# A change to a kernel

A Trainium2 kernel in Tile for eight cores. Each change is traced through the code before it is run; then its result is given, and at the end why.

## The inputs

From the reference program:

~~~python
D_MODEL = 1024
BATCH = 1
SEQ = 2048
DEPTH = 1
CTX_LEN = 256
GRID_W = 64
HEAD_SIZE = 64
N_HEADS_A = 16
WIDTH_A = N_HEADS_A * HEAD_SIZE
WIDTH_B = D_MODEL
CONV_K = 31
LORA_W = 64
LORA_A = 64
RWKV_COLS = 3 * WIDTH_A + 2 * LORA_W + 2 * LORA_A
IN_COLS = RWKV_COLS + WIDTH_A + 2 * WIDTH_B + WIDTH_B + 2 * D_MODEL
MOD_COLS = 3 * D_MODEL
NORM_EPS = 1e-6
LNX_EPS = 64e-5
LN_EPS = 1e-5
kernel_name = 'bidir_rwkv7_conformer_hybrid_dit'
_first_inputs = setup_float32
_narrow_inputs = setup_float32
~~~

The reference program's inputs, by name, type and shape, before any split over the cores:

~~~text
x: bfloat16 [1, 2048, 1024]
c: bfloat16 [1, 1024]
ctx: bfloat16 [1, 256, 1024]
c_ctx: bfloat16 [1024]
norm_w: bfloat16 [1, 1024]
w_mod: bfloat16 [1, 1024, 3072]
b_mod: bfloat16 [1, 3072]
w_in: bfloat16 [1, 1024, 9472]
mu_shift: bfloat16 [1, 3328]
w0: bfloat16 [1, 2, 1024]
w2: bfloat16 [1, 2, 64, 1024]
a0: bfloat16 [1, 2, 1024]
a2: bfloat16 [1, 2, 64, 1024]
k_k: bfloat16 [1, 1024]
k_a: bfloat16 [1, 1024]
r_k: bfloat16 [1, 16, 64]
lnx_w: bfloat16 [1, 1024]
lnx_b: bfloat16 [1, 1024]
conv_w: bfloat16 [1, 31, 1024]
conv_b: bfloat16 [1, 1024]
cln_w: bfloat16 [1, 1024]
cln_b: bfloat16 [1, 1024]
w_proj_a: bfloat16 [1, 1024, 1024]
w_proj_b: bfloat16 [1, 1024, 1024]
w_out: bfloat16 [1, 1024, 1024]
final_norm_w: bfloat16 [1024]
~~~

## The kernel

This version passes the check below. Parts that the changes do not touch are left out, as marked.

~~~python
from contextlib import ExitStack
import concourse.bass as bass
from concourse import mybir
dt = mybir.dt
AF = mybir.ActivationFunctionType
ALU = mybir.AluOpType
B16, F32, I32 = dt.bfloat16, dt.float32, dt.int32
SH = ("core_a", "core_b", "hbm")
EC = 0.6065306597126334
GROUPS = [list(range(8))]
RW = 3072
GA, U0, G0, GB, MA, MB = 3328, 4352, 5376, 6400, 7424, 8448
def input_shard_spec():
    return {
        "ctx": (None, SH, None),
        "w_mod": (None, None, SH), "b_mod": (None, SH),
        "w0": (None, None, SH), "a0": (None, None, SH),
        "w2": (None, None, None, SH), "a2": (None, None, None, SH),
        "k_k": (None, SH), "k_a": (None, SH), "r_k": (None, SH, None),
        "lnx_w": (None, SH), "lnx_b": (None, SH),
        "conv_w": (None, None, SH), "conv_b": (None, SH),
    }
def kernel(tc, ins, outs):
    nc = tc.nc
    V, S, P, PE, SP = nc.vector, nc.scalar, nc.gpsimd, nc.tensor, nc.sync
    pid = nc.partition_id()
    HS = [slice(0, 64), slice(64, 128)]
    es = ExitStack()
    with es:
        per = es.enter_context(tc.sbuf_pool(name="per", bufs=1))
# ... lines 31 to 33 left out
        def psm(shape=(128, 512), d=F32):
            return mm.tile(list(shape), d, name="psm", tag="mm")
        def pss(shape=(128, 512), d=F32):
            return sc.tile(list(shape), d, name="pss", tag="sc")
        def newton(pool, x, shape, tag):
            y = pool.tile(shape, F32, name="nwy", tag=tag[0] if isinstance(tag, tuple) else tag + "y")
            t = pool.tile(shape, F32, name="nwt", tag=tag[1] if isinstance(tag, tuple) else tag + "t")
            V.tensor_scalar(out=y[:].bitcast(I32), in0=x.bitcast(I32), scalar1=-0.5, scalar2=1597463007.0, op0=ALU.mult, op1=ALU.add)
            for _ in range(2):
                V.tensor_tensor(out=t[:], in0=y[:], in1=y[:], op=ALU.mult)
                V.scalar_tensor_tensor(out=t[:], in0=t[:], scalar=-0.5, in1=x, op0=ALU.mult, op1=ALU.mult)
                V.scalar_tensor_tensor(out=y[:], in0=t[:], scalar=1.5, in1=y[:], op0=ALU.add, op1=ALU.mult)
            return y
        RS = tc.sbuf_pool(name="rs", bufs=1, side="right")
        rs_ = RS.__enter__()
        A = tc.sbuf_pool(name="pa", bufs=1)
        pa = A.__enter__()
        row = lambda ap: ap.rearrange("(r c) -> r c", c=128)
        xo = pa.tile([128, 2, 1024], B16, name="xo")
        toff = (pid * 128 + 512, (pid * 128 + 1536) % 2048)
# ... lines 54 to 56 left out
        v0 = pa.tile([24, 128], B16, name="v0")
        S.dma_start(out=v0[0:8, :], in_=row(ins["c"][0]))
        S.dma_start(out=v0[8:16, :], in_=row(ins["c_ctx"][:]))
        S.dma_start(out=v0[16:24, :], in_=row(ins["norm_w"][0]))
        co = pa.tile([32, 1024], B16, name="co")
        S.dma_start(out=co[:], in_=ins["ctx"][0])
        ident = per.tile([128, 128], B16, name="ident")
        P.memset(ident[:], 0.0)
        P.affine_select(out=ident[:], in_=ident[:], compare_op=ALU.not_equal, fill=1.0, base=0, pattern=[[-1, 128]], channel_multiplier=1)
        wm = pa.tile([128, 8, 384], B16, name="wm")
        SP.dma_start(out=wm[:], in_=ins["w_mod"][0].rearrange("(k p) c -> p k c", p=128))
        bmt = pa.tile([128, 384], B16, name="bmt")
        V.memset(bmt[:], 0.0)
        SP.dma_start(out=bmt[0:1, :], in_=ins["b_mod"][:, :])
        wlow = pa.tile([128, 8, 256], B16, name="wlow")
        SP.dma_start(out=wlow[:], in_=ins["w_in"][0, :, RW:RW + 256].rearrange("(k p) c -> p k c", p=128))
        wh = pa.tile([128, 6, 8, 128], B16, name="wh")
        for j, off in ((1, 1024), (0, 0), (2, 2048), (3, G0), (4, U0), (5, GA)):
            SP.dma_start(out=wh[:, j], in_=ins["w_in"][0, :, bass.ds(pid * 128 + off, 128)].rearrange("(k p) c -> p k c", p=128))
        vr = pa.tile([84, 128], B16, name="vr")
        P.dma_start(out=vr[0:8, :], in_=row(ins["norm_w"][0]))
        P.dma_start(out=vr[8:16, :], in_=row(ins["cln_w"][0]))
        P.dma_start(out=vr[16:24, :], in_=row(ins["cln_b"][0]))
        P.dma_start(out=vr[24:26, :], in_=ins["a0"][0])
        for r, n in ((26, "k_k"), (27, "k_a"), (29, "lnx_w"), (30, "lnx_b"), (31, "conv_b")):
            P.dma_start(out=vr[r:r + 1, :], in_=row(ins[n][0]))
        P.dma_start(out=vr[28:29, :], in_=row(ins["r_k"][0].rearrange("h c -> (h c)")))
        for j in range(3):
            SP.dma_start(out=vr[32 + j:33 + j, :], in_=ins["mu_shift"][:, bass.ds(pid * 128 + 1024 * j, 128)])
        P.dma_start(out=vr[35:37, :], in_=row(ins["mu_shift"][0, RW:RW + 256]))
        P.dma_start(out=vr[37:68, :], in_=ins["conv_w"][0])
        P.dma_start(out=vr[68:76, :], in_=row(ins["c"][0]))
        P.dma_start(out=vr[76:84, :], in_=row(ins["c_ctx"][:]))
        w2p = per.tile([128, 2, 128], B16, name="w2p")
        a2p = per.tile([128, 2, 128], B16, name="a2p")
        w0t = per.tile([128, 256], B16, name="w0t")
        V.memset(w2p[:], 0.0)
        V.memset(a2p[:], 0.0)
        V.memset(w0t[:], 0.0)
        for d in range(2):
            P.dma_start(out=w2p[HS[d], d, :], in_=ins["w2"][0, d])
            P.dma_start(out=a2p[HS[d], d, :], in_=ins["a2"][0, d])
        P.dma_start(out=w0t[0:1, :], in_=ins["w0"][0].rearrange("d c -> (d c)").unsqueeze(0))
        one = pa.tile([128, 128], B16, name="one")
        V.memset(one[:], 1.0)
        payx = [pa.tile([128, 8, 128], B16, name=f"payx{b}") for b in range(2)]
        payc = pa.tile([128, 8, 32], B16, name="payc")
        def own(i):
            src, n, dst = ((xo[:, 0, :], 128, payx[0]), (xo[:, 1, :], 128, payx[1]), (co[:], 32, payc))[i]
            ssq = pa.tile([128, 1], F32, name=f"ssq{i}")
            junk = pa.tile([128, 1024], B16, name="junk", tag="junk", bufs=2)
# ... lines 108 to 110 left out
            xs = pa.tile([128, 1024], B16, name=f"xs{i}")
# ... lines 112 to 120 left out
        v0t = pa.tile([128, 24], F32, name="v0t")
        V.tensor_copy(out=v0t[:], in_=v0p[:])
        nw = v0t[:, 16:24]
        cth = pa.tile([128, 16], F32, name="cth")
        S.activation(out=cth[:], in_=v0t[:, 0:16], func=AF.Tanh, scale=0.5)
        csil = pa.tile([128, 8, 2], B16, name="csil")
        csf = pa.tile([128, 16], F32, name="csf")
        V.scalar_tensor_tensor(out=csf[:], in0=cth[:], scalar=1.0, in1=v0t[:, 0:16], op0=ALU.add, op1=ALU.mult)
        V.tensor_scalar(out=csil[:].rearrange("p k w -> p w k"), in0=csf[:].rearrange("p (w k) -> p w k", w=2), scalar1=0.5, scalar2=None, op0=ALU.mult)
# ... lines 130 to 134 left out
        modl = pa.tile([128, 6], F32, name="modl")
        V.tensor_copy(out=modl[:], in_=mps[:])
        own(2)
        own(1)
        moda = per.tile([128, 8, 6], F32, name="moda")
        hc = pa.tile([128, 8, 8, 32], B16, name="hc")
        hx = [pa.tile([128, 8, 8, 128], B16, name=f"hx{b}") for b in range(2)]
        with tc.collective(replica_groups=GROUPS, shared_outs=[hx[0][:], moda[:], hc[:], hx[1][:]], sems=4) as cc:
            send = lambda o, i, r, pat: cc.remote_dma_broadcast_einops(o[:], i[:], remote_sem=cc.sems[r], repeat=pat)
            incs = [send(hx[0], payx[0], 0, "R p k t -> S p k R t"), send(moda, modl, 1, "R p f -> S p R f"),
                    send(hc, payc, 2, "R p k t -> S p k R t"), send(hx[1], payx[1], 3, "R p k t -> S p k R t")]
            for i, t in enumerate((hx[0], moda, hc, hx[1])):
                cc.wait_inc(cc.sems[i], incs[i], acquire=[t[:]])
        tri = {}
        for nm, step, op in (("Us", 1, ALU.is_gt), ("Ui", 1, ALU.is_ge), ("Ls", -1, ALU.is_gt), ("Li", -1, ALU.is_ge)):
            t = pa.tile([128, 128], B16, name="tri" + nm)
            P.affine_select(out=t[:], in_=one[:], compare_op=op, fill=0.0, base=0, pattern=[[step, 128]], channel_multiplier=-step)
            tri[nm] = t
        mA = [per.tile([128, 128], B16, name=f"mA{d}") for d in range(2)]
        mN = [per.tile([128, 64], B16, name=f"mN{d}") for d in range(2)]
        TI = [per.tile([128, 128], B16, name=f"TI{d}") for d in range(2)]
        TS = [per.tile([128, 128], B16, name=f"TS{d}") for d in range(2)]
        I1 = per.tile([128, 64], B16, name="I1")
        I2 = per.tile([128, 64], F32, name="I2")
        NI2 = per.tile([128, 512], B16, name="NI2")
        J1 = per.tile([128, 128], B16, name="J1")
        J2 = per.tile([128, 2], B16, name="J2")
        CM = per.tile([128, 128], B16, name="CM")
        for t in TI + TS + [J1, J2]:
            V.memset(t[:], 0.0)
        for h in range(2):
# ... lines 166 to 170 left out
            for d, (i, s) in enumerate((("Ui", "Us"), ("Li", "Ls"))):
                V.tensor_copy(out=TI[d][hs, hs], in_=tri[i][hs, hs])
                V.tensor_copy(out=TS[d][hs, hs], in_=tri[s][hs, hs])
            V.tensor_copy(out=I1[hs, :], in_=ident[hs, hs])
            V.tensor_scalar(out=I2[hs, :], in0=ident[hs, hs], scalar1=2.0, scalar2=None, op0=ALU.mult)
            V.tensor_scalar(out=NI2[hs, :].rearrange("p (c t) -> p c t", t=64), in0=ident[hs, hs].unsqueeze(1).to_broadcast([64, 8, 64]), scalar1=-2.0, scalar2=None, op0=ALU.mult)
            V.memset(J1[hs, hs], 1.0)
            V.memset(J2[hs, h:h + 1], 1.0)
        V.scalar_tensor_tensor(out=CM[:], in0=J1[:], scalar=-1.0 / 64, in1=ident[:], op0=ALU.mult, op1=ALU.add)
        ON = per.tile([128, 128], B16, name="ON")
        V.memset(ON[:], 1.0 / 1024)
        orow = per.tile([128, 128], B16, name="orow")
        V.memset(orow[:], 0.0)
        V.memset(orow[0:1, :], 1.0)
        vps = pss([128, 84], B16)
        PE.transpose(vps[:], vr[:], ident[0:84, 0:84])
        vec = per.tile([128, 84], F32, name="vec")
        V.tensor_copy(out=vec[:], in_=vps[:])
        clw, clb = vec[:, 8:16], vec[:, 16:24]
        mu = vec[:, 32:37]
        omu = per.tile([128, 5], F32, name="omu")
        V.tensor_scalar(out=omu[:], in0=mu, scalar1=-1.0, scalar2=1.0, op0=ALU.mult, op1=ALU.add)
        dv = per.tile([128, 8], F32, name="dv")
        V.tensor_scalar(out=dv[:, 0:2], in0=vec[:, 24:26], scalar1=0.5, scalar2=None, op0=ALU.mult)
        V.tensor_scalar(out=dv[:, 2:3], in0=vec[:, 27:28], scalar1=0.5, scalar2=None, op0=ALU.mult)
        V.tensor_scalar(out=dv[:, 3:4], in0=vec[:, 27:28], scalar1=-0.5, scalar2=1.0, op0=ALU.mult, op1=ALU.add)
        V.tensor_scalar(out=dv[:, 4:5], in0=vec[:, 26:27], scalar1=-1.0, scalar2=None, op0=ALU.mult)
        V.tensor_scalar(out=dv[:, 5:6], in0=vec[:, 29:30], scalar1=0.5, scalar2=None, op0=ALU.mult)
        cw = per.tile([128, 31], F32, name="cw")
        V.tensor_scalar(out=cw[:], in0=vec[:, 37:68], scalar1=0.5, scalar2=None, op0=ALU.mult)
        Jrk = per.tile([128, 128], B16, name="Jrk")
        V.tensor_scalar(out=Jrk[:], in0=J1[:], scalar1=vec[:, 28:29], scalar2=None, op0=ALU.mult)
        mod = moda[:].rearrange("p r (j w) -> p (r j) w", w=2)
        msc = per.tile([128, 2, 8], F32, name="msc")
        for w in range(2):
            V.scalar_tensor_tensor(out=msc[:, w, :], in0=mod[:, 8:16, w], scalar=1.0, in1=nw, op0=ALU.add, op1=ALU.mult)
        hown = per.tile([128, 8, 288], B16, name="hown")
        def modulate(eng, out, in_, k, w):
            if eng is S:
                S.activation(out=out, in_=in_, func=AF.Identity, scale=msc[:, w, k:k + 1], bias=mod[:, k, w:w + 1])
            else:
                eng.tensor_scalar(out=out, in0=in_, scalar1=msc[:, w, k:k + 1], scalar2=mod[:, k, w:w + 1], op0=ALU.mult, op1=ALU.add)
        for k in range(8):
            modulate(V, hown[:, k, 256:288], payc[:, k, :], k, 1)
            for b in range(2):
                modulate(V, hown[:, k, 128 * b:128 * b + 128], payx[b][:, k, :], k, 0)
        for k in range(8):
            t = hc[:, k].rearrange("p r t -> p (r t)")
            modulate((V, V, V, P, V, S, V, S)[k], t, t, k, 1)
        lowp = pa.tile([128, 2, 288], B16, name="lowp")
        for j in range(2):
            lp = psm([128, 288])
            for k in range(8):
                PE.matmul(lp[:], lhsT=wlow[:, k, 128 * j:128 * j + 128], rhs=hown[:, k, :], start=(k == 0), stop=(k == 7))
            V.tensor_copy(out=lowp[:, j, :], in_=lp[:])
        hl = pa.tile([128, 2, 8, 288], B16, name="hl")
        with tc.collective(replica_groups=GROUPS, shared_outs=[hl[:]], sems=1) as cc:
            (r,) = cc.sems
            inc = cc.remote_dma_broadcast_einops(hl[:], lowp[:], remote_sem=r, repeat="R p k t -> S p k R t")
            cc.wait_inc(r, inc, acquire=[hl[:]])
        for b in range(2):
            for k in range(8):
                t = hx[b][:, k].rearrange("p r t -> p (r t)")
                modulate((V, V, S, V, P, V, S, V)[k], t, t, k, 0)
        WHERE = {0: (1, 4), 1: (0, 0), 2: (0, 4), 3: (1, 0)}
        XPN, XSN = 34 * 66 + 260, 32 * 66 + 256
        XPs = [pa.tile([128, XPN], B16, name=f"XP{i}") for i in range(2)]
        for t in XPs:
            V.memset(t[:], 0.0)
        def project(j, evac):
            pc = psm([128, 256])
            for k in range(8):
                PE.matmul(pc[:], lhsT=wh[:, j, k, :], rhs=hc[:, k].rearrange("p r t -> p (r t)"), start=(k == 0), stop=(k == 7))
            evac(-1, pc)
            project_x(j, evac)
        def project_x(j, evac):
            for g in (1, 2, 3, 0):
                px = psm()
                b, r0 = WHERE[g]
                rhs = hx[b][:, :, r0:r0 + 4, :]
                for k in range(8):
                    PE.matmul(px[:], lhsT=wh[:, j, k, :], rhs=rhs[:, k].rearrange("p r t -> p (r t)"), start=(k == 0), stop=(k == 7))
                evac(g, px)
        def shift_mix(XP, j, out):
            XS = pa.tile([128, XSN], B16, name="XS", tag="XS", bufs=2)
# ... lines 256 to 271 left out
        lw0 = pa.tile([128, 2304], B16, name="lw0")
        tw = rs_.tile([128, 2304], B16, name="tw")
        lw1 = rs_.tile([128, 2304], B16, name="lw1")
        rt = per.tile([128, 2304], B16, name="rt")
        kt_ = rs_.tile([128, 2304], B16, name="kt_")
        vt_ = per.tile([128, 2304], B16, name="vt_")
        c0 = 34 * 66 + 2
        def fill(XP):
            def evac(g, ps):
                if g < 0:
                    S.copy(out=XP[:, c0:c0 + 256], in_=ps[:])
                else:
                    o = XP[:, 66 * (1 + 8 * g):66 * (9 + 8 * g)].rearrange("p (r c) -> p r c", c=66)[:, :, 0:64]
                    S.copy(out=o, in_=ps[:].rearrange("p (r c) -> p r c", c=64))
            return evac
        for j, out in ((0, lw0), (1, lw1)):
            XP = XPs[j]
# ... lines 289 to 295 left out
        S.activation(out=tw[:], in_=lw0[:], func=AF.Tanh)
# ... lines 297 to 299 left out
        ksq = pa.tile([128, 2304], B16, name="ksq")
        nkk = rs_.tile([128, 2304], B16, name="nkk")
        S.activation(out=ksq[:], in_=kt_[:], func=AF.Square, scale=vec[:, 26:27])
# ... lines 303 to 305 left out
        ksf = pa.tile([128, 36], F32, name="ksf")
        V.tensor_scalar(out=ksf[:], in0=kss[:], scalar1=1e-24, scalar2=None, op0=ALU.max)
        kinv = newton(pa, ksf[:], [128, 36], "n1")
        kib = pa.tile([128, 36, 64], B16, name="kib")
        V.tensor_copy(out=kib[:], in_=kinv[:].unsqueeze(2).to_broadcast([128, 36, 64]))
        V.tensor_scalar(out=nkk[:], in0=kt_[:], scalar1=dv[:, 4:5], scalar2=None, op0=ALU.mult)
        for g in range(5):
            t0, nb = (0, 2) if g == 0 else (256 + 512 * (g - 1), 4)
            bp = pss([128, 128 * nb])
            for i in range(nb):
                tb = t0 // 128 + i
                PE.matmul(bp[:, 128 * i:128 * i + 128], lhsT=kib[:, 2 * tb:2 * tb + 2, :].rearrange("p a b -> p (a b)"), rhs=ident[:], start=True, stop=True)
            V.tensor_tensor(out=nkk[:, t0:t0 + 128 * nb], in0=nkk[:, t0:t0 + 128 * nb], in1=bp[:], op=ALU.mult)
        sga = per.tile([128, 2048], B16, name="sga")
        tg = pa.tile([128, 2048], B16, name="tg")
        zp = per.tile([128, 2048 + 32], B16, name="zp")
        V.memset(zp[:], 0.0)
        def ev_g(g, ps):
            S.activation(out=tg[:, 512 * g:512 * g + 512], in_=ps[:], func=AF.Tanh, scale=0.5)
        def ev_u(g, ps):
            V.scalar_tensor_tensor(out=zp[:, 15 + 512 * g:15 + 512 * g + 512], in0=tg[:, 512 * g:512 * g + 512], scalar=1.0, in1=ps[:], op0=ALU.add, op1=ALU.mult)
        def ev_ga(g, ps):
            t = pa.tile([128, 512], B16, name="tga", tag="tga", bufs=2)
            S.activation(out=t[:], in_=ps[:], func=AF.Tanh, scale=0.5)
            V.scalar_tensor_tensor(out=sga[:, 512 * g:512 * g + 512], in0=t[:], scalar=1.0, in1=ps[:], op0=ALU.add, op1=ALU.mult)
        project_x(3, ev_g)
        project_x(4, ev_u)
        project_x(5, ev_ga)
        A.__exit__(None, None, None)
        pb = es.enter_context(tc.sbuf_pool(name="pb", bufs=1, reuse_waits="tile"))
        R_ = tc.sbuf_pool(name="tr", bufs=1, side="right")
        tr = R_.__enter__()
        Y0 = pb.tile([128, 32, 64], B16, name="Y0")
        vt = pb.tile([128, 36, 64], B16, name="vt")
        Gt = pb.tile([128, 2, 36], F32, name="Gt")
        P1 = pb.tile([128, 2048], B16, name="P1")
        proc = [list(range(36)), [3, 2, 1, 0] + list(range(35, 3, -1))]
        carry = [None, None]
        def batch(d, c0_, nch, lane):
# ... lines 345 to 347 left out
            T = lambda nm, shape, dd=B16: tr.tile(shape, dd, name=nm, tag=f"{al.get(nm, nm)}_{lane}")
# ... lines 349 to 389 left out
            AR = T("AR", [128, nch, 2, 64])
# ... lines 391 to 447 left out
            P.tensor_tensor(out=At[:], in0=bc(I1[:]), in1=Ab[:, :, 0:64], op=ALU.subtract)
            P.tensor_tensor(out=Am[:], in0=bc(I1[:]), in1=Nm[:], op=ALU.subtract)
            yield
            for it in range(5):
                pe_ = pss([128, nch, 64])
                rhs = At if it % 2 == 0 else Am
                fold = it % 2 == 1
                if fold:
                    for hs in HS:
                        PE.matmul(pe_[hs, :, :].rearrange("p c t -> p (c t)"), lhsT=ident[hs, hs], rhs=NI2[hs, 0:n], start=True, stop=False)
                for c in range(nch):
                    for hs in HS:
                        PE.matmul(pe_[hs, c, :], lhsT=X[hs, c, :], rhs=rhs[hs, c, :], start=not fold, stop=not fold or c == nch - 1)
                E_ = T(f"E{it % 2}", [128, nch, 64])
                if it % 2 == 0:
                    V.tensor_tensor(out=E_[:], in0=bc(I2[:]), in1=pe_[:], op=ALU.subtract)
                else:
                    S.activation(out=E_[:], in_=pe_[:], func=AF.Copy, scale=-1.0)
                yield
                px2 = pss([128, nch, 64])
                for c in range(nch):
                    for hs in HS:
                        PE.matmul(px2[hs, c, :], lhsT=X[hs, c, :], rhs=E_[hs, c, :], start=True, stop=True)
                X = T(f"X{it % 2}", [128, nch, 64])
                if it % 2 == 0:
                    S.copy(out=X[:], in_=px2[:])
                else:
                    V.tensor_copy(out=X[:], in_=px2[:])
                yield
            pv = pss([128, nch, 64])
            for c in range(nch):
                for hs in HS:
                    PE.matmul(pv[hs, c, :], lhsT=Ak[hs, c, 0:64], rhs=vt[hs, c0_ + c, :], start=True, stop=True)
            S.copy(out=RWt[:, :, 0:64], in_=pv[:])
            yield
            XT = T("XT", [128, nch, 128])
# ... lines 484 to 515 left out
            for i, c in enumerate(order):
# ... lines 517 to 522 left out
                else:
                    carry[d] = pb.tile([128, 64], B16, name=f"car{d}", tag=f"car{d}", bufs=2)
# ... lines 525 to 527 left out
                else:
                    cp = chp.tile([128, 64], F32, name="cp", tag="cp")
# ... lines 530 to 547 left out
        bft = lambda shape, nm, bufs=1, tag=None, dd=B16: pb.tile(shape, dd, name=nm, tag=tag or nm, bufs=bufs)
        tmb = pb.tile([128, 3, 8, 256], B16, name="tmb")
        fnw = pb.tile([128, 1024], B16, name="fnw")
        gr = pb.tile([128, 1024], F32, name="gr")
        wpo = pb.tile([128, 8, 1024], B16, name="wpo")
        W = {}
        def wpiece(src, q):
            t = bft([128, 8, 256], "tpw", 4)
            SP.dma_start(out=t[:], in_=src[:, 256 * q:256 * q + 256].rearrange("(k p) c -> p k c", p=128))
            return t
        def filler():
            dg = bft([128, 32, 128], "dg")
            for i in range(31):
                V.tensor_scalar(out=dg[:, i, :], in0=ident[:], scalar1=cw[:, i:i + 1], scalar2=None, op0=ALU.mult)
            yield
            zc = bft([128, 8, 2, 128], "zc", tag="yb")
            for g in range(4):
                cp = psm()
                for i in range(31):
                    PE.matmul(cp[:], lhsT=dg[:, i, :], rhs=zp[:, 512 * g + i:512 * g + i + 512], start=(i == 0), stop=(i == 30))
                    if i % 6 == 5:
                        yield
                b, r0 = WHERE[g]
                S.activation(out=zc[:, r0:r0 + 4, b, :], in_=cp[:].rearrange("p (s t) -> p s t", t=128), func=AF.Identity, bias=vec[:, 31:32])
            za = bft([128, 8, 2, 128], "za")
            with tc.collective(replica_groups=GROUPS, shared_outs=[za[:]], sems=1) as cc:
                (r,) = cc.sems
                inc = cc.remote_dma_broadcast_einops(za[:], zc[:], remote_sem=r, rearrange="R p S b t -> S p R b t")
                cc.wait_inc(r, inc, acquire=[za[:]])
            SP.dma_start(out=fnw[:], in_=ins["final_norm_w"][:].partition_broadcast(128))
            SP.dma_start(out=wpo[:], in_=ins["w_out"][0].rearrange("(k p) c -> p k c", p=128))
            for wi, off in enumerate((GB, MA, MB)):
                for q in range(4):
                    tw_ = wpiece(ins["w_in"][0, :, off:off + 1024], q)
                    ps = psm([128, 2, 256])
                    for m in range(2):
                        for k in range(8):
                            PE.matmul(ps[:, m, :], lhsT=tw_[:, k, 128 * m:128 * m + 128], rhs=hown[:, k, 0:256], start=(k == 0), stop=(k == 7))
                        yield
                    o = tmb[:, wi, 2 * q:2 * q + 2, :]
                    S.activation(out=o, in_=ps[:], func=AF.Tanh, scale=0.5)
                    if wi == 0:
                        V.scalar_tensor_tensor(out=o, in0=o, scalar=1.0, in1=ps[:], op0=ALU.add, op1=ALU.mult)
            zf = za[:].rearrange("p r b t -> p r (b t)")
            mp = psm([128, 256])
            for k in range(8):
                PE.matmul(mp[:], lhsT=ON[:], rhs=zf[:, k, :], start=(k == 0), stop=(k == 7))
            zm = bft([128, 256], "zm", tag="z0")
            S.copy(out=zm[:], in_=mp[:])
            zmb = zm[:].unsqueeze(1).to_broadcast([128, 8, 256])
            V.tensor_tensor(out=zf, in0=zf, in1=zmb, op=ALU.subtract)
            yield
            yb = bft([128, 8, 256], "yb")
            S.activation(out=yb[:], in_=zf, func=AF.Square)
            yield
            vp_ = psm([128, 256])
            for k in range(8):
                PE.matmul(vp_[:], lhsT=ON[:], rhs=yb[:, k, :], start=(k == 0), stop=(k == 7))
            zv = bft([128, 256], "zv", tag="P2", dd=F32)
            V.tensor_scalar(out=zv[:], in0=vp_[:], scalar1=1e-5, scalar2=None, op0=ALU.add)
            zr = newton(pb, zv[:], [128, 256], ("yc", "rb"))
            zrb = bft([128, 256], "zrb", tag="z0")
            V.tensor_copy(out=zrb[:], in_=zr[:])
            yield
            V.tensor_tensor(out=zf, in0=zf, in1=zrb[:].unsqueeze(1).to_broadcast([128, 8, 256]), op=ALU.mult)
            for k in range(8):
                V.tensor_scalar(out=zf[:, k, :], in0=zf[:, k, :], scalar1=clw[:, k:k + 1], scalar2=clb[:, k:k + 1], op0=ALU.mult, op1=ALU.add)
            yield
            S.activation(out=yb[:], in_=zf, func=AF.Tanh, scale=0.5)
            V.scalar_tensor_tensor(out=yb[:], in0=yb[:], scalar=1.0, in1=zf, op0=ALU.add, op1=ALU.mult)
            P.tensor_tensor(out=yb[:], in0=yb[:], in1=tmb[:, 0], op=ALU.mult)
            yield
            gh, gl = bft([128, 8], "gh"), bft([128, 8], "gl")
            V.tensor_scalar(out=gh[:], in0=mod[:, 16:24, 0], scalar1=0.5, scalar2=None, op0=ALU.mult)
            V.scalar_tensor_tensor(out=gl[:], in0=mod[:, 16:24, 0], scalar=0.5, in1=gh[:], op0=ALU.mult, op1=ALU.subtract)
            for q in range(2):
                gp = psm()
# ... lines 625 to 629 left out
            for q in range(4):
# ... lines 631 to 638 left out
                V.tensor_tensor(out=o, in0=o, in1=ps[:], op=ALU.mult)
        def readout(g, ya):
            t0, r0 = 512 * g, WHERE[g][1]
            P2 = bft([128, 512], "P2")
# ... lines 643 to 665 left out
        def finish(hb, ya):
# ... lines 667 to 670 left out
            with tc.collective(replica_groups=GROUPS, shared_outs=[yr[:]], sems=1) as cc:
                (r,) = cc.sems
                inc = cc.remote_dma_broadcast_einops(yr[:], ya[:], remote_sem=r, rearrange="R p S t -> S p R t")
                cc.wait_inc(r, inc, acquire=[yr[:]])
            yield
            mg = bft([128, 8, 128], "mg")
# ... lines 677 to 686 left out
            for q in range(2):
                sl = slice(512 * q, 512 * q + 512)
                ps = psm()
                for k in range(8):
                    PE.matmul(ps[:], lhsT=mg[:, k, :], rhs=wpo[:, k, sl], start=(k == 0), stop=(k == 7))
                yield
                V.tensor_tensor(out=oo[:, sl], in0=gr[:, sl], in1=ps[:], op=ALU.mult)
                V.tensor_tensor(out=oo[:, sl], in0=oo[:, sl], in1=xr[:, sl], op=ALU.add)
            jk = bft([128, 1024], "jk", tag="yr")
            s1 = bft([128, 1], "s1", dd=F32)
            S.activation(out=jk[:], in_=oo[:], func=AF.Square, accum_out=s1[:])
# ... lines 698 to 705 left out
            with tc.collective(replica_groups=GROUPS, shared_outs=[t[:] for t in of], sems=3) as cc:
                incs = [cc.remote_dma_broadcast_einops(of[q][:], fin[q][:], remote_sem=cc.sems[q], repeat="R p c -> S p R c") for q in range(3)]
                for q in range(3):
                    cc.wait_inc(cc.sems[q], incs[q], acquire=[of[q][:]])
            for q, (o, w, _) in enumerate(parts):
                for (t0, r0, nr) in (((512, 0, 8),) if hb == 0 else ((1536, 0, 4), (0, 4, 4))):
                    SP.dma_start(out=outs[0][0, t0:t0 + 128 * nr, o:o + w].rearrange("(r p) c -> p r c", p=128), in_=of[q][:, r0:r0 + nr, :])
            yield
        done = set()
        def aux():
            yield from filler()
            ya = bft([128, 8, 128], "ya")
            for g in (2, 1):
                while not {(0, g), (1, g)} <= done:
                    yield
                yield from readout(g, ya)
            yield from finish(0, ya)
        def lane_run(lane, d, c0_, nch):
            yield from batch(d, c0_, nch, lane)
            done.add((d, (c0_ - 4) // 8))
        todo = [(0, 0, 4), (1, 0, 4), (0, 4, 8), (1, 28, 8), (0, 12, 8), (1, 20, 8), (0, 20, 8), (1, 12, 8), (0, 28, 8), (1, 4, 8)]
        NL, STAG, FSTART, FRATE = 3, 10, 6, 0.75
        live = [None] * NL
        fill = aux()
        tick = acc = 0
        def step(gen):
            try:
                next(gen)
                return gen
            except StopIteration:
                return None
# ... lines 737 to 759 left out
~~~

## The check

Each version is built for the chip and then run in the instruction-level simulator with its race detector on. The run must end, and the outputs must be finite and agree with the reference within bounds. A version can fail by a data race, a semaphore race, a deadlock, NaN or inf, wrong values, a read of memory that it has not written, or a refusal by the build. The simulator fills memory that was never written with NaN and refuses most reads of bytes that still belong to an earlier tile. Tile gives a tile its slot at its first write; tiles of one tag take their slots in the order in which the code first writes them, while other ready work may be reordered; a deadlock over slots is found when the kernel is built. The race detector takes semaphore waits and drains, with what follows from them, as order. Queue order serves between TensorE's matmuls and transposes, except in the row-tile case below; on another engine it does not order a compute instruction's write after an earlier compute instruction's read, whatever the distance. It also counts as data races, when nothing orders them, two engines on one PSUM bank and 32-partition quadrant, reads included; two matmuls from different row tiles of one tiling mode into one bank and quadrant; and two Pool instructions in which different Q7 cores both read or both write the same 16 partitions, the cores being counted from each operand's start partition. A wait on an engine's compute instruction covers its earlier compute instructions. Most reads of SBUF or PSUM bytes last written under another tensor's name are refused, padding included.

## Change 1, to the kernel above

~~~diff
--- before.py
+++ after.py
@@ -44,6 +44,7 @@
                 V.scalar_tensor_tensor(out=t[:], in0=t[:], scalar=-0.5, in1=x, op0=ALU.mult, op1=ALU.mult)
                 V.scalar_tensor_tensor(out=y[:], in0=t[:], scalar=1.5, in1=y[:], op0=ALU.add, op1=ALU.mult)
             return y
+        dpool = es.enter_context(tc.tile_pool(name="dp", bufs=1, space=bass.MemoryType.DRAM))
         RS = tc.sbuf_pool(name="rs", bufs=1, side="right")
         rs_ = RS.__enter__()
         A = tc.sbuf_pool(name="pa", bufs=1)
@@ -70,33 +71,10 @@
         SP.dma_start(out=bmt[0:1, :], in_=ins["b_mod"][:, :])
         wlow = pa.tile([128, 8, 256], B16, name="wlow")
         SP.dma_start(out=wlow[:], in_=ins["w_in"][0, :, RW:RW + 256].rearrange("(k p) c -> p k c", p=128))
-        wh = pa.tile([128, 6, 8, 128], B16, name="wh")
-        for j, off in ((1, 1024), (0, 0), (2, 2048), (3, G0), (4, U0), (5, GA)):
-            SP.dma_start(out=wh[:, j], in_=ins["w_in"][0, :, bass.ds(pid * 128 + off, 128)].rearrange("(k p) c -> p k c", p=128))
-        vr = pa.tile([84, 128], B16, name="vr")
-        P.dma_start(out=vr[0:8, :], in_=row(ins["norm_w"][0]))
-        P.dma_start(out=vr[8:16, :], in_=row(ins["cln_w"][0]))
-        P.dma_start(out=vr[16:24, :], in_=row(ins["cln_b"][0]))
-        P.dma_start(out=vr[24:26, :], in_=ins["a0"][0])
-        for r, n in ((26, "k_k"), (27, "k_a"), (29, "lnx_w"), (30, "lnx_b"), (31, "conv_b")):
-            P.dma_start(out=vr[r:r + 1, :], in_=row(ins[n][0]))
-        P.dma_start(out=vr[28:29, :], in_=row(ins["r_k"][0].rearrange("h c -> (h c)")))
-        for j in range(3):
-            SP.dma_start(out=vr[32 + j:33 + j, :], in_=ins["mu_shift"][:, bass.ds(pid * 128 + 1024 * j, 128)])
-        P.dma_start(out=vr[35:37, :], in_=row(ins["mu_shift"][0, RW:RW + 256]))
-        P.dma_start(out=vr[37:68, :], in_=ins["conv_w"][0])
-        P.dma_start(out=vr[68:76, :], in_=row(ins["c"][0]))
-        P.dma_start(out=vr[76:84, :], in_=row(ins["c_ctx"][:]))
-        w2p = per.tile([128, 2, 128], B16, name="w2p")
-        a2p = per.tile([128, 2, 128], B16, name="a2p")
-        w0t = per.tile([128, 256], B16, name="w0t")
-        V.memset(w2p[:], 0.0)
-        V.memset(a2p[:], 0.0)
-        V.memset(w0t[:], 0.0)
-        for d in range(2):
-            P.dma_start(out=w2p[HS[d], d, :], in_=ins["w2"][0, d])
-            P.dma_start(out=a2p[HS[d], d, :], in_=ins["a2"][0, d])
-        P.dma_start(out=w0t[0:1, :], in_=ins["w0"][0].rearrange("d c -> (d c)").unsqueeze(0))
+        wh = pa.tile([128, 4, 8, 128], B16, name="wh")
+        wug = pa.tile([128, 8, 2, 128], B16, name="wug")
+        for dst, off in ((wh[:, 1], 1024), (wh[:, 0], 0), (wh[:, 2], 2048), (wug[:, :, 0, :], G0), (wug[:, :, 1, :], U0), (wh[:, 3], GA)):
+            SP.dma_start(out=dst, in_=ins["w_in"][0, :, bass.ds(pid * 128 + off, 128)].rearrange("(k p) c -> p k c", p=128))
         one = pa.tile([128, 128], B16, name="one")
         V.memset(one[:], 1.0)
         payx = [pa.tile([128, 8, 128], B16, name=f"payx{b}") for b in range(2)]
@@ -145,6 +123,32 @@
                     send(hc, payc, 2, "R p k t -> S p k R t"), send(hx[1], payx[1], 3, "R p k t -> S p k R t")]
             for i, t in enumerate((hx[0], moda, hc, hx[1])):
                 cc.wait_inc(cc.sems[i], incs[i], acquire=[t[:]])
+        vr = pa.tile([84, 128], B16, name="vr")
+        P.dma_start(out=vr[0:8, :], in_=row(ins["norm_w"][0]))
+        P.dma_start(out=vr[8:16, :], in_=row(ins["cln_w"][0]))
+        P.dma_start(out=vr[16:24, :], in_=row(ins["cln_b"][0]))
+        P.dma_start(out=vr[24:26, :], in_=ins["a0"][0])
+        for r, n in ((26, "k_k"), (27, "k_a"), (29, "lnx_w"), (30, "lnx_b"), (31, "conv_b")):
+            P.dma_start(out=vr[r:r + 1, :], in_=row(ins[n][0]))
+        P.dma_start(out=vr[28:29, :], in_=row(ins["r_k"][0].rearrange("h c -> (h c)")))
+        for j in range(3):
+            SP.dma_start(out=vr[32 + j:33 + j, :], in_=ins["mu_shift"][:, bass.ds(pid * 128 + 1024 * j, 128)])
+        P.dma_start(out=vr[35:37, :], in_=row(ins["mu_shift"][0, RW:RW + 256]))
+        P.dma_start(out=vr[37:68, :], in_=ins["conv_w"][0])
+        P.dma_start(out=vr[68:76, :], in_=row(ins["c"][0]))
+        P.dma_start(out=vr[76:84, :], in_=row(ins["c_ctx"][:]))
+        w2p = per.tile([128, 2, 128], B16, name="w2p")
+        a2p = per.tile([128, 2, 128], B16, name="a2p")
+        w0t = per.tile([128, 256], B16, name="w0t")
+        V.memset(w2p[:], 0.0)
+        V.memset(a2p[:], 0.0)
+        V.memset(w0t[:], 0.0)
+        for d in range(2):
+            P.dma_start(out=w2p[HS[d], d, :], in_=ins["w2"][0, d])
+            P.dma_start(out=a2p[HS[d], d, :], in_=ins["a2"][0, d])
+        P.dma_start(out=w0t[0:1, :], in_=ins["w0"][0].rearrange("d c -> (d c)").unsqueeze(0))
+        cbt = per.tile([128, 128], B16, name="cbt")
+        P.dma_start(out=cbt[:], in_=ins["conv_b"][0].partition_broadcast(128))
         tri = {}
         for nm, step, op in (("Us", 1, ALU.is_gt), ("Ui", 1, ALU.is_ge), ("Ls", -1, ALU.is_gt), ("Li", -1, ALU.is_ge)):
             t = pa.tile([128, 128], B16, name="tri" + nm)
@@ -156,7 +160,6 @@
         TS = [per.tile([128, 128], B16, name=f"TS{d}") for d in range(2)]
         I1 = per.tile([128, 64], B16, name="I1")
         I2 = per.tile([128, 64], F32, name="I2")
-        NI2 = per.tile([128, 512], B16, name="NI2")
         J1 = per.tile([128, 128], B16, name="J1")
         J2 = per.tile([128, 2], B16, name="J2")
         CM = per.tile([128, 128], B16, name="CM")
@@ -173,12 +176,9 @@
                 V.tensor_copy(out=TS[d][hs, hs], in_=tri[s][hs, hs])
             V.tensor_copy(out=I1[hs, :], in_=ident[hs, hs])
             V.tensor_scalar(out=I2[hs, :], in0=ident[hs, hs], scalar1=2.0, scalar2=None, op0=ALU.mult)
-            V.tensor_scalar(out=NI2[hs, :].rearrange("p (c t) -> p c t", t=64), in0=ident[hs, hs].unsqueeze(1).to_broadcast([64, 8, 64]), scalar1=-2.0, scalar2=None, op0=ALU.mult)
             V.memset(J1[hs, hs], 1.0)
             V.memset(J2[hs, h:h + 1], 1.0)
         V.scalar_tensor_tensor(out=CM[:], in0=J1[:], scalar=-1.0 / 64, in1=ident[:], op0=ALU.mult, op1=ALU.add)
-        ON = per.tile([128, 128], B16, name="ON")
-        V.memset(ON[:], 1.0 / 1024)
         orow = per.tile([128, 128], B16, name="orow")
         V.memset(orow[:], 0.0)
         V.memset(orow[0:1, :], 1.0)
@@ -196,8 +196,10 @@
         V.tensor_scalar(out=dv[:, 3:4], in0=vec[:, 27:28], scalar1=-0.5, scalar2=1.0, op0=ALU.mult, op1=ALU.add)
         V.tensor_scalar(out=dv[:, 4:5], in0=vec[:, 26:27], scalar1=-1.0, scalar2=None, op0=ALU.mult)
         V.tensor_scalar(out=dv[:, 5:6], in0=vec[:, 29:30], scalar1=0.5, scalar2=None, op0=ALU.mult)
-        cw = per.tile([128, 31], F32, name="cw")
-        V.tensor_scalar(out=cw[:], in0=vec[:, 37:68], scalar1=0.5, scalar2=None, op0=ALU.mult)
+        Pm = per.tile([128, 128], B16, name="Pm")
+        P.memset(Pm[:], 0.0)
+        for base in (-63, -191):
+            P.affine_select(out=Pm[:], in_=Pm[:], compare_op=ALU.not_equal, fill=1.0, base=base, pattern=[[1, 128]], channel_multiplier=1)
         Jrk = per.tile([128, 128], B16, name="Jrk")
         V.tensor_scalar(out=Jrk[:], in0=J1[:], scalar1=vec[:, 28:29], scalar2=None, op0=ALU.mult)
         mod = moda[:].rearrange("p r (j w) -> p (r j) w", w=2)
@@ -211,12 +213,17 @@
             else:
                 eng.tensor_scalar(out=out, in0=in_, scalar1=msc[:, w, k:k + 1], scalar2=mod[:, k, w:w + 1], op0=ALU.mult, op1=ALU.add)
         for k in range(8):
+            t = hc[:, k].rearrange("p r t -> p (r t)")
+            modulate((V, V, V, P, V, S, V, S)[k], t, t, k, 1)
+        def mod_hx(b):
+            for k in range(8):
+                t = hx[b][:, k].rearrange("p r t -> p (r t)")
+                modulate((V, S, V, P, V, S, V, V)[k], t, t, k, 0)
+        mod_hx(0)
+        for k in range(8):
             modulate(V, hown[:, k, 256:288], payc[:, k, :], k, 1)
             for b in range(2):
                 modulate(V, hown[:, k, 128 * b:128 * b + 128], payx[b][:, k, :], k, 0)
-        for k in range(8):
-            t = hc[:, k].rearrange("p r t -> p (r t)")
-            modulate((V, V, V, P, V, S, V, S)[k], t, t, k, 1)
         lowp = pa.tile([128, 2, 288], B16, name="lowp")
         for j in range(2):
             lp = psm([128, 288])
@@ -228,10 +235,7 @@
             (r,) = cc.sems
             inc = cc.remote_dma_broadcast_einops(hl[:], lowp[:], remote_sem=r, repeat="R p k t -> S p k R t")
             cc.wait_inc(r, inc, acquire=[hl[:]])
-        for b in range(2):
-            for k in range(8):
-                t = hx[b][:, k].rearrange("p r t -> p (r t)")
-                modulate((V, V, S, V, P, V, S, V)[k], t, t, k, 0)
+        mod_hx(1)
         WHERE = {0: (1, 4), 1: (0, 0), 2: (0, 4), 3: (1, 0)}
         XPN, XSN = 34 * 66 + 260, 32 * 66 + 256
         XPs = [pa.tile([128, XPN], B16, name=f"XP{i}") for i in range(2)]
@@ -317,20 +321,34 @@
                 PE.matmul(bp[:, 128 * i:128 * i + 128], lhsT=kib[:, 2 * tb:2 * tb + 2, :].rearrange("p a b -> p (a b)"), rhs=ident[:], start=True, stop=True)
             V.tensor_tensor(out=nkk[:, t0:t0 + 128 * nb], in0=nkk[:, t0:t0 + 128 * nb], in1=bp[:], op=ALU.mult)
         sga = per.tile([128, 2048], B16, name="sga")
-        tg = pa.tile([128, 2048], B16, name="tg")
-        zp = per.tile([128, 2048 + 32], B16, name="zp")
-        V.memset(zp[:], 0.0)
-        def ev_g(g, ps):
-            S.activation(out=tg[:, 512 * g:512 * g + 512], in_=ps[:], func=AF.Tanh, scale=0.5)
-        def ev_u(g, ps):
-            V.scalar_tensor_tensor(out=zp[:, 15 + 512 * g:15 + 512 * g + 512], in0=tg[:, 512 * g:512 * g + 512], scalar=1.0, in1=ps[:], op0=ALU.add, op1=ALU.mult)
+        zt = pa.tile([128, 16, 128], B16, name="zt")
         def ev_ga(g, ps):
             t = pa.tile([128, 512], B16, name="tga", tag="tga", bufs=2)
             S.activation(out=t[:], in_=ps[:], func=AF.Tanh, scale=0.5)
             V.scalar_tensor_tensor(out=sga[:, 512 * g:512 * g + 512], in0=t[:], scalar=1.0, in1=ps[:], op0=ALU.add, op1=ALU.mult)
-        project_x(3, ev_g)
-        project_x(4, ev_u)
-        project_x(5, ev_ga)
+        zd = dpool.tile([2080, 128], B16, name="zd")
+        hk = dpool.tile([128, 160], B16, name="hk")
+        cwT = pa.tile([128, 160], B16, name="cwT")
+        zero = pa.tile([32, 128], B16, name="zero")
+        V.memset(zero[:], 0.0)
+        V.memset(cwT[:], 0.0)
+        V.tensor_copy(out=cwT[:, 63:94], in_=vec[:, 37:68])
+        SP.dma_start(out=hk[:, :], in_=cwT[:])
+        SP.dma_start(out=zd[0:15, :], in_=zero[0:15, :])
+        SP.dma_start(out=zd[2063:2080, :], in_=zero[0:17, :])
+        for i in range(0, 16, 2):
+            b, r0, j = i // 8, i % 8, (i + 4) % 16
+            pu = psm([128, 2, 2, 128])
+            for a in range(2):
+                for k in range(8):
+                    PE.matmul(pu[:, a].rearrange("p w c -> p (w c)"), lhsT=hx[b][:, k, r0 + a, :], rhs=wug[:, k].rearrange("p w c -> p (w c)"), start=(k == 0), stop=(k == 7))
+            tg = pa.tile([128, 2, 128], B16, name="tg", tag="tg", bufs=2)
+            S.activation(out=tg[:], in_=pu[:, :, 0, :], func=AF.Tanh, scale=0.5)
+            V.scalar_tensor_tensor(out=zt[:, j:j + 2, :], in0=tg[:], scalar=1.0, in1=pu[:, :, 1, :], op0=ALU.add, op1=ALU.mult)
+            if i % 8 == 6:
+                for j0, j1 in ((4, 12),) if b == 0 else ((12, 16), (0, 4)):
+                    SP.dma_start(out=zd[15 + 128 * j0:15 + 128 * j1, :].rearrange("(j p) c -> p j c", p=128), in_=zt[:, j0:j1, :])
+        project_x(3, ev_ga)
         A.__exit__(None, None, None)
         pb = es.enter_context(tc.sbuf_pool(name="pb", bufs=1, reuse_waits="tile"))
         R_ = tc.sbuf_pool(name="tr", bufs=1, side="right")
@@ -451,28 +469,18 @@
             for it in range(5):
                 pe_ = pss([128, nch, 64])
                 rhs = At if it % 2 == 0 else Am
-                fold = it % 2 == 1
-                if fold:
-                    for hs in HS:
-                        PE.matmul(pe_[hs, :, :].rearrange("p c t -> p (c t)"), lhsT=ident[hs, hs], rhs=NI2[hs, 0:n], start=True, stop=False)
                 for c in range(nch):
                     for hs in HS:
-                        PE.matmul(pe_[hs, c, :], lhsT=X[hs, c, :], rhs=rhs[hs, c, :], start=not fold, stop=not fold or c == nch - 1)
+                        PE.matmul(pe_[hs, c, :], lhsT=X[hs, c, :], rhs=rhs[hs, c, :], start=True, stop=True)
                 E_ = T(f"E{it % 2}", [128, nch, 64])
-                if it % 2 == 0:
-                    V.tensor_tensor(out=E_[:], in0=bc(I2[:]), in1=pe_[:], op=ALU.subtract)
-                else:
-                    S.activation(out=E_[:], in_=pe_[:], func=AF.Copy, scale=-1.0)
+                V.tensor_tensor(out=E_[:], in0=bc(I2[:]), in1=pe_[:], op=ALU.subtract)
                 yield
                 px2 = pss([128, nch, 64])
                 for c in range(nch):
                     for hs in HS:
                         PE.matmul(px2[hs, c, :], lhsT=X[hs, c, :], rhs=E_[hs, c, :], start=True, stop=True)
                 X = T(f"X{it % 2}", [128, nch, 64])
-                if it % 2 == 0:
-                    S.copy(out=X[:], in_=px2[:])
-                else:
-                    V.tensor_copy(out=X[:], in_=px2[:])
+                S.copy(out=X[:], in_=px2[:])
                 yield
             pv = pss([128, nch, 64])
             for c in range(nch):
@@ -549,31 +557,38 @@
         tmb = pb.tile([128, 3, 8, 256], B16, name="tmb")
         fnw = pb.tile([128, 1024], B16, name="fnw")
         gr = pb.tile([128, 1024], F32, name="gr")
-        wpo = pb.tile([128, 8, 1024], B16, name="wpo")
         W = {}
         def wpiece(src, q):
             t = bft([128, 8, 256], "tpw", 4)
             SP.dma_start(out=t[:], in_=src[:, 256 * q:256 * q + 256].rearrange("(k p) c -> p k c", p=128))
             return t
         def filler():
-            dg = bft([128, 32, 128], "dg")
-            for i in range(31):
-                V.tensor_scalar(out=dg[:, i, :], in0=ident[:], scalar1=cw[:, i:i + 1], scalar2=None, op0=ALU.mult)
+            z2 = bft([128, 2, 16, 128], "z2", tag="dg")
+            wk = bft([128, 128, 64], "wk", tag="wpo")
+            hka, zda = hk[:, :], zd[:, :]
+            for q in range(4):
+                SP.dma_start(out=wk[0:94, 32 * q:32 * q + 32, :], in_=bass.AP(hka.tensor, hka.offset + 160 * 32 * q, [[1, 94], [160, 32], [1, 64]]))
+            for e in range(2):
+                for i0, i1 in ((0, 12), (12, 16)):
+                    SP.dma_start(out=z2[0:94, e, i0:i1, :], in_=bass.AP(zda.tensor, zda.offset + (128 * ((i0 + 4) % 16) + 64 * e) * 128, [[128, 94], [128 * 128, i1 - i0], [1, 128]]))
             yield
             zc = bft([128, 8, 2, 128], "zc", tag="yb")
-            for g in range(4):
-                cp = psm()
-                for i in range(31):
-                    PE.matmul(cp[:], lhsT=dg[:, i, :], rhs=zp[:, 512 * g + i:512 * g + i + 512], start=(i == 0), stop=(i == 30))
-                    if i % 6 == 5:
+            for q in range(4):
+                cp = psm([128, 32, 16])
+                for c in range(32):
+                    for e in range(2):
+                        PE.matmul(cp[64 * e:64 * e + 64, c, :], lhsT=wk[0:94, 32 * q + c, :], rhs=z2[0:94, e, :, 32 * q + c], start=True, stop=True)
+                    if c % 8 == 7:
                         yield
-                b, r0 = WHERE[g]
-                S.activation(out=zc[:, r0:r0 + 4, b, :], in_=cp[:].rearrange("p (s t) -> p s t", t=128), func=AF.Identity, bias=vec[:, 31:32])
+                ch = slice(32 * q, 32 * q + 32)
+                V.scalar_tensor_tensor(out=zc[:, :, :, ch].rearrange("p r b c -> p c b r"), in0=cp[:].rearrange("p c (b r) -> p c b r", b=2), scalar=0.5,
+                                       in1=cbt[:, ch].unsqueeze(2).unsqueeze(3).to_broadcast([128, 32, 2, 8]), op0=ALU.mult, op1=ALU.add)
             za = bft([128, 8, 2, 128], "za")
             with tc.collective(replica_groups=GROUPS, shared_outs=[za[:]], sems=1) as cc:
                 (r,) = cc.sems
-                inc = cc.remote_dma_broadcast_einops(za[:], zc[:], remote_sem=r, rearrange="R p S b t -> S p R b t")
+                inc = cc.remote_dma_broadcast_einops(za[:], zc[:], remote_sem=r, rearrange="R p S b c -> S p R b c")
                 cc.wait_inc(r, inc, acquire=[za[:]])
+            wpo = W["o"] = bft([128, 8, 1024], "wpo")
             SP.dma_start(out=fnw[:], in_=ins["final_norm_w"][:].partition_broadcast(128))
             SP.dma_start(out=wpo[:], in_=ins["w_out"][0].rearrange("(k p) c -> p k c", p=128))
             for wi, off in enumerate((GB, MA, MB)):
@@ -588,34 +603,36 @@
                     S.activation(out=o, in_=ps[:], func=AF.Tanh, scale=0.5)
                     if wi == 0:
                         V.scalar_tensor_tensor(out=o, in0=o, scalar=1.0, in1=ps[:], op0=ALU.add, op1=ALU.mult)
-            zf = za[:].rearrange("p r b t -> p r (b t)")
-            mp = psm([128, 256])
-            for k in range(8):
-                PE.matmul(mp[:], lhsT=ON[:], rhs=zf[:, k, :], start=(k == 0), stop=(k == 7))
-            zm = bft([128, 256], "zm", tag="z0")
-            S.copy(out=zm[:], in_=mp[:])
-            zmb = zm[:].unsqueeze(1).to_broadcast([128, 8, 256])
-            V.tensor_tensor(out=zf, in0=zf, in1=zmb, op=ALU.subtract)
-            yield
             yb = bft([128, 8, 256], "yb")
-            S.activation(out=yb[:], in_=zf, func=AF.Square)
-            yield
-            vp_ = psm([128, 256])
-            for k in range(8):
-                PE.matmul(vp_[:], lhsT=ON[:], rhs=yb[:, k, :], start=(k == 0), stop=(k == 7))
-            zv = bft([128, 256], "zv", tag="P2", dd=F32)
-            V.tensor_scalar(out=zv[:], in0=vp_[:], scalar1=1e-5, scalar2=None, op0=ALU.add)
-            zr = newton(pb, zv[:], [128, 256], ("yc", "rb"))
-            zrb = bft([128, 256], "zrb", tag="z0")
-            V.tensor_copy(out=zrb[:], in_=zr[:])
-            yield
-            V.tensor_tensor(out=zf, in0=zf, in1=zrb[:].unsqueeze(1).to_broadcast([128, 8, 256]), op=ALU.mult)
-            for k in range(8):
-                V.tensor_scalar(out=zf[:, k, :], in0=zf[:, k, :], scalar1=clw[:, k:k + 1], scalar2=clb[:, k:k + 1], op0=ALU.mult, op1=ALU.add)
-            yield
-            S.activation(out=yb[:], in_=zf, func=AF.Tanh, scale=0.5)
-            V.scalar_tensor_tensor(out=yb[:], in0=yb[:], scalar=1.0, in1=zf, op0=ALU.add, op1=ALU.mult)
-            P.tensor_tensor(out=yb[:], in0=yb[:], in1=tmb[:, 0], op=ALU.mult)
+            zs = bft([128, 4], "zs", dd=F32)
+            for b in range(2):
+                S.activation(out=yb[:, 4 * b:4 * b + 4, :].rearrange("p k t -> p (k t)").rearrange("p (r c) -> p r c", c=128), in_=za[:, :, b, :], func=AF.Identity, accum_out=zs[:, b:b + 1])
+            V.tensor_scalar(out=zs[:, 0:2], in0=zs[:, 0:2], scalar1=1.0 / 1024, scalar2=None, op0=ALU.mult)
+            for b in range(2):
+                V.tensor_scalar(out=za[:, :, b, :], in0=za[:, :, b, :], scalar1=zs[:, b:b + 1], scalar2=None, op0=ALU.subtract)
+                S.activation(out=yb[:, 4 * b:4 * b + 4, :].rearrange("p k t -> p (k t)").rearrange("p (r c) -> p r c", c=128), in_=za[:, :, b, :], func=AF.Square, accum_out=zs[:, 2 + b:3 + b])
+            yield
+            V.tensor_scalar(out=zs[:, 2:4], in0=zs[:, 2:4], scalar1=1.0 / 1024, scalar2=1e-5, op0=ALU.mult, op1=ALU.add)
+            zr = newton(pb, zs[:, 2:4], [128, 2], "n2")
+            zn = bft([128, 8, 256], "zn")
+            for b in range(2):
+                Pb = bft([128, 128], f"Pb{b}")
+                V.tensor_scalar(out=Pb[:], in0=Pm[:], scalar1=zr[:, b:b + 1], scalar2=None, op0=ALU.mult)
+                for q in range(2):
+                    zp = psm([128, 4, 128])
+                    for m in range(4):
+                        PE.matmul(zp[:, m, :], lhsT=za[:, 4 * q + m, b, :], rhs=Pb[:], start=True, stop=True)
+                    for m in range(4):
+                        k = 4 * q + m
+                        o = zn[:, k, 128 * b:128 * b + 128]
+                        if m % 2:
+                            V.tensor_scalar(out=o, in0=zp[:, m, :], scalar1=clw[:, k:k + 1], scalar2=clb[:, k:k + 1], op0=ALU.mult, op1=ALU.add)
+                        else:
+                            S.activation(out=o, in_=zp[:, m, :], func=AF.Identity, scale=clw[:, k:k + 1], bias=clb[:, k:k + 1])
+                    yield
+            S.activation(out=yb[:], in_=zn[:], func=AF.Tanh, scale=0.5)
+            V.scalar_tensor_tensor(out=yb[:], in0=yb[:], scalar=1.0, in1=zn[:], op0=ALU.add, op1=ALU.mult)
+            V.tensor_tensor(out=yb[:], in0=yb[:], in1=tmb[:, 0], op=ALU.mult)
             yield
             gh, gl = bft([128, 8], "gh"), bft([128, 8], "gl")
             V.tensor_scalar(out=gh[:], in0=mod[:, 16:24, 0], scalar1=0.5, scalar2=None, op0=ALU.mult)
@@ -688,7 +705,7 @@
                 sl = slice(512 * q, 512 * q + 512)
                 ps = psm()
                 for k in range(8):
-                    PE.matmul(ps[:], lhsT=mg[:, k, :], rhs=wpo[:, k, sl], start=(k == 0), stop=(k == 7))
+                    PE.matmul(ps[:], lhsT=mg[:, k, :], rhs=W["o"][:, k, sl], start=(k == 0), stop=(k == 7))
                 yield
                 V.tensor_tensor(out=oo[:, sl], in0=gr[:, sl], in1=ps[:], op=ALU.mult)
                 V.tensor_tensor(out=oo[:, sl], in0=oo[:, sl], in1=xr[:, sl], op=ALU.add)
~~~

### Trace

1. Hunks in order.
 - `dpool`, a DRAM pool, is added.
 - `wh` shrinks to 4 weights; `wug` [128,8,2,128] takes G0 and U0.
 - The loads of `vr`, `w2p`, `a2p`, `w0t` move after the first collective; `cbt` is added.
 - `NI2`, `ON`, `cw` go; `Pm` comes.
 - `hc` and `hx[0]` are modulated before `hown`, `hx[1]` after the `hl` collective.
 - The gated product goes to `zt` and then DRAM `zd`; taps go to DRAM `hk`.
 - The iteration in `batch` loses its folded form.
 - `filler` does the convolution as a Toeplitz matmul (`wk`, `z2`; tags "wpo", "dg"), writes `zc` and `za` with time on partitions, and normalises through `zs`, `Pb`, `zn`.
 - `wpo` becomes `W["o"]`.

2. Weights. The j uses are now `wh[:, 0..2]` for `project` and `wh[:, 3]` = GA for `project_x(3, ev_ga)`. `wug[:, :, 0, :]` holds G0 and slot 1 holds U0, so `pu[:, :, 0, :]` is the gate that goes into Tanh and `pu[:, :, 1, :]` is u. That matches the old pair `ev_g`, `ev_u`.

3. Moved loads. `vr` rows written: 0-23, 24-25, 26 to 31, 32-34, 35-36, 37-67, 68-75, 76-83, so all 84 are written before `PE.transpose(vps[:], vr[:], ...)`. Could an unseen line between the old and new places read `vr` or `w2p`? Lines 108 to 110, 112 to 120 and 130 to 134 are left out; the printed lines around them use `v0p`, `csil`, `mps`, and nothing printed there names the moved tiles. `cbt` is filled on all partitions by a broadcast DMA of 128 values.

4. Modulation. `msc` and `moda` exist before `mod_hx(0)`. Every k of `hc`, `hx[0]` and `hx[1]` is modulated once, before `project`. Pool takes k = 3 in place from partition 0, so each Q7 core keeps its own partitions.

5. The gated product. `pu` is 2·2·128 fp32 = 2 KiB, one bank. a=0 finishes its eight k before a=1 issues `start`, so clearing the bank's bits cuts no open group. i=0: b=0, r0=0, j=4. i=6: j=10, then zd rows for j 4..11. i=8: j=12. i=14: b=1, r0=6, j=2, then j 12..15 and 0..3. `WHERE` puts tokens 512.. at (0,0) and tokens 0.. at (1,4), which agrees. `zt` is fully written before each DMA. S and V both read `pu`, but V also reads `tg`, which S produces, so a wait separates them.

6. DRAM coverage. zd rows: 0-14 zero, 15-2062 data, 2063-2079 zero (17 rows), 2080 in all. hk is written whole from `cwT`, 63:94 being the taps. Reads of wk: index p+m up to 93+63 = 156 < 160. Reads of z2: row 128·15 + 64 + 93 = 2077 < 2080. Are the hand-built APs ordered after the writes? They carry `hka.tensor` and `zda.tensor`, the tiles' own handles, and Tile tracks accesses by tensor, so the RAW waits follow if the tracker takes a raw AP like any other. That residual doubt stays. A DMA that reads an earlier DMA's bytes needs that semaphore, as the Trainium skill's page on DMA says; Tile is what emits it. With 94 partitions k = 2, and 94·32/2 = 1504 runs per engine, far below 65,535.

7. Convolution values. `wk[p,c,m]` = hk[c, p+m], nonzero at tap i = p+m-63. The sum over p takes zd row 128j+64e+i+63-m, so partition 64e+m holds token 64e+63-m of block j. The old form took `zp[t+i]` with the same 15-element lead. Only rows 0:94 of `wk` and `z2` are written, and only those are read. The factor 0.5, formerly in `cw`, is the `scalar=0.5` of the evacuation, and the bias is added from `cbt`. Correct, with time reversed within 64.

8. Convolution PSUM. `cp` is 32·16 fp32 = 2 KiB. Each matmul has K=94 from partition 0 and M=64 at partition 0 or 64: one row tile, two column tiles in different quadrants. Every matmul is a complete group on its own 16 columns, so clearing bits harms nothing.

9. Evacuation shapes. `zc[..., ch]` as p c b r: steps 1, 128, 256; `cp` 16, 8, 1; `cbt` 1, 0, 0. Three free dims each; one PSUM tensor input. Column 8b+r is i, agreeing with `z2`'s order (i 0..11 from j 4..15, 12..15 from j 0..3).

10. Exchange. S is the destination r, R the source channel block; `za[:, R, b, c]` holds channel 128R+c of the receiving core's tokens. That is why statistics can run along the free axes with `accum_out` in fp32 `zs`. S writes zs 0:2, V scales, subtracts; S squares into 2:4; V divides and adds 1e-5, and `newton` gets a [128,2] fp32 slice. All bytes are written first.

11. Undoing the reversal. `Pm` is 1 where p+t = 63 (p, t < 64) and where p+t = 191 (both ≥ 64). Token 64e+63-m from partition 64e+m: e=0 gives sum 63, e=1 gives 64+m+127-m = 191. Matches. `Pb` row t' carries that token's reciprocal deviation, and out[ch, t] lands in `zn[:, k, 128b+t]`, the column order of `tmb`.

12. Do V and S collide on bank `zp`? The evacuation alternates: odd m on V, even m on S, both reading one bank and all quadrants. The skill's PSUM page says reads against reads collide. Tile serializes same-bank pairs of two engines within one tensor, so a semaphore separates them, at a cost in time only.

13. Slots. "wpo": `wk` is 128·64·2 = 16 KiB, `wpo` 8·1024·2 = 16 KiB; `wpo` is written after the last conv matmul in code, and wk's readers wait for nothing of `wpo`'s. "dg": `z2` 8 KiB, as `dg` was. "yb": `zc` then `yb`, as earlier; the send of `zc` precedes `za`'s reads. `W["o"]` is set in `filler`, which `aux` runs to its end before `finish(0, ya)`; the place of the other `finish` call is left out.

14. Space. per: removed 1024 + 256 + 124 + 4160 = 5564 bytes, added 256 + 256 = 512. pb: `zn` 4096, `Pb0` and `Pb1` 512, `zs`, `n2y`, `n2t` 32 = 4640 bytes. Net about 400 bytes less while `pb` lives. pa grows by `zt` 4096, `tg` 1024, `cwT` 320, `zero` 256, less old `tg` 4096, so 1600 against per's 5052. No refusal follows.

15. The iteration. `E_ = 2I - X·rhs` is what both old branches computed; each matmul is now its own group. `I2` is fp32 SBUF, `pe_` the only PSUM input. `px2` is evacuated by S alone, and Tile orders it with the next matmuls. Values agree.

16. Leftover names. `zf`, `ON`, `cw`, `tg` and the old `zp` appear in no remaining printed line. Lines 625 to 629 and 631 to 638 are left out, and could matter if they named `zf`.

17. Weighing. Indices, reversal, scale, bank use and slots all close. The riskiest new access is the Toeplitz read through `bass.AP(zda.tensor, ...)`, closed by carrying the tile's own handle and staying at row 2077 of 2080. The forecast is a pass, with the unseen lines and the raw DRAM APs as the remaining risk.

Verdict before the run: it passes the check (chance of passing: 77 in 100).

### Result

The version was refused by the build.

~~~text
AssertionError: scalar_tensor_tensor: in1 lowers to [[128, 128], [1, 32], [0, 2], [0, 8]], which has 3 free dimensions of more than one element; the compiler back end takes at most two besides the partition dimension (contiguous dimensions merge: slice or rearrange the operand so that they do, or issue one scalar_tensor_tensor per outer index) (the compiler back end: "ScalarTensorTensor instruction requires 2D or 3D inputs")
~~~

## Trying a fix

The message says that `in1` of a `scalar_tensor_tensor` lowers to [128, 128] for the partitions plus [1, 32], [0, 2], [0, 8], three free dimensions where two are allowed. That is `cbt[:, ch].unsqueeze(2).unsqueeze(3).to_broadcast([128, 32, 2, 8])` in the new evacuation of `cp` in `filler`: 32 channels, 2 of b, 8 of r. The output is no simpler: `zc` is [128, 8, 2, 128], so c, b, r step 1, 128 and 256, and b with r cannot merge in that order. A repair that keeps `scalar_tensor_tensor` has to leave at most two free dimensions in every operand. One instruction per b does so: the output has [1, 32], [256, 8], `cp` has [16, 32], [1, 8] and `cbt` has [1, 32], [0, 8]. The other new `scalar_tensor_tensor` calls, on `zt` and `zn`, need at most two.

~~~diff
--- before.py
+++ after.py
@@ -582,6 +582,7 @@
                         yield
                 ch = slice(32 * q, 32 * q + 32)
-                V.scalar_tensor_tensor(out=zc[:, :, :, ch].rearrange("p r b c -> p c b r"), in0=cp[:].rearrange("p c (b r) -> p c b r", b=2), scalar=0.5,
-                                       in1=cbt[:, ch].unsqueeze(2).unsqueeze(3).to_broadcast([128, 32, 2, 8]), op0=ALU.mult, op1=ALU.add)
+                for b in range(2):
+                    V.scalar_tensor_tensor(out=zc[:, :, b, ch].rearrange("p r c -> p c r"), in0=cp[:, :, 8 * b:8 * b + 8], scalar=0.5,
+                                           in1=cbt[:, ch].unsqueeze(2).to_broadcast([128, 32, 8]), op0=ALU.mult, op1=ALU.add)
             za = bft([128, 8, 2, 128], "za")
             with tc.collective(replica_groups=GROUPS, shared_outs=[za[:]], sems=1) as cc:
~~~

Each of the two instructions now has two free dimensions in all three operands. Column 8b+r of `cp` still reaches `zc[:, r, b, c]`, and the two write disjoint bytes, so values and order are kept. No tile or semaphore is added by hand. The build stopped early, so a later fault may have been hidden: the raw DRAM access patterns, the space of the pools or a left-out line. That leaves a pass likely but not sure. Chance of passing: 77 in 100.

The patched version passed the check.

The run confirms the split per `b`: the patched version builds and passes in the simulator; it was not run on a chip. The patch cures the fault; its only cost is two instructions per `q` in place of one. "In every operand" is more than the message shows: it names `in1` and quotes "2D or 3D inputs", and no run tested a three-dimension output. The raw DRAM reads passed with the rest; no hunk was tested alone.

## Why change 1 failed

The deciding rule is the build's own: a `scalar_tensor_tensor` input may keep at most two free dimensions of more than one element after contiguous ones merge, and a zero step spread over two dimensions still counted as two.

Before the change no such operand existed here. Channels stood on partitions, so the convolution bias was `bias=vec[:, 31:32]`, one value per partition, in an `S.activation`. With time on partitions the bias varies along the free axis, and here it enters as a broadcast tensor.

On a chip. The build refuses this version, so no program exists and nothing reaches a chip.

The trace in hindsight. Step 9 went wrong. It wrote "Three free dims each; one PSUM tensor input" and went on as though three free dimensions were legal for this instruction; only the PSUM-input rule was tested. Its "each" also overlooks that the three dimensions of `cp` are one contiguous run and merge. The limit comes from the message. The printed code gave a hint: no other printed `scalar_tensor_tensor` has an operand with three free dimensions that cannot merge.

Step 17 repeated the error by placing the main risk in the DRAM reads, with which the patched version passed. Step 16 lists `tg` among the names that are gone, but the new gated-product loop defines and reads a tile of that name; no harm comes of it.

The sums of step 14 add correctly: 5564 - 512 = 5052 bytes less in `per` against 4640 more in `pb` leaves 412, its "about 400". They count neither padding nor the 512 bytes of tag "z0", whose printed users `zm` and `zrb` are gone. No space fault followed.

To carry over. When an evacuation is rewritten as one `scalar_tensor_tensor` on permuted or broadcast views, lower each input to steps and counts, merge what is contiguous, and check that at most two free dimensions of more than one element remain. The message speaks of inputs only; keeping the output to two as well, as the patch does, is the cautious course, not a rule shown here.
